# A change to a kernel

A Trainium2 kernel in Tile for eight cores. Each change is traced through the code before it is run; then its result is given, and at the end why.

## The inputs

From the reference program:

~~~python
D_MODEL = 2048
BATCH = 1
SEQ = 512
DEPTH = 1
N_MIXERS = 4
D_FF = 4 * D_MODEL
EPS = 1e-6
NEG = -1e30
FORCE = 1e30
CONV_WIDTH = 31
NSA_HEADS = 16
NSA_HEAD_DIM = D_MODEL // NSA_HEADS
NSA_KV_GROUPS = 4
NSA_HPG = NSA_HEADS // NSA_KV_GROUPS
CMP_BLOCK = 32
CMP_STRIDE = 16
SEL_BLOCK = 64
SEL_TOPK = 16
WINDOW = 512
NSA_Q_CHUNK = 32
POOL_WINDOWS = (2, 4, 8, 16)
POOL_GROUPS = len(POOL_WINDOWS)
POOL_GROUP_DIM = D_MODEL // POOL_GROUPS
MLA_HEADS = 16
MLA_NOPE_DIM = 128
MLA_ROPE_DIM = 64
MLA_V_DIM = 128
MLA_Q_RANK = 512
MLA_KV_RANK = 256
ROPE_THETA = 10000.0
MLA_Q_CHUNK = 128
N_USES = tuple((DEPTH - m + N_MIXERS - 1) // N_MIXERS for m in range(N_MIXERS))
kernel_name = "hybrid_conv_nsa_pool_mla_trunk"
~~~

The reference program's inputs, by name, type and shape, before any split over the cores:

~~~text
x: bfloat16 [1, 512, 2048]
c: bfloat16 [1, 2048]
ada_w: bfloat16 [1, 2048, 12288]
ada_b: bfloat16 [1, 12288]
norm1_g: bfloat16 [1, 2048]
norm2_g: bfloat16 [1, 2048]
mlp_w1: bfloat16 [1, 2048, 8192]
mlp_w2: bfloat16 [1, 8192, 2048]
final_g: bfloat16 [2048]
conv_w_in: bfloat16 [1, 2048, 4096]
conv_b_in: bfloat16 [1, 4096]
conv_w_dw: bfloat16 [1, 31, 2048]
conv_b_dw: bfloat16 [1, 2048]
conv_ln_g: bfloat16 [1, 2048]
conv_ln_b: bfloat16 [1, 2048]
conv_w_out: bfloat16 [1, 2048, 2048]
conv_b_out: bfloat16 [1, 2048]
nsa_w_q: bfloat16 [0, 2048, 2048]
nsa_w_kv_cmp: bfloat16 [0, 2048, 1024]
nsa_w_kv_slc: bfloat16 [0, 2048, 1024]
nsa_w_kv_win: bfloat16 [0, 2048, 1024]
nsa_cmp_pe: bfloat16 [0, 2, 32, 128]
nsa_cmp_w1: bfloat16 [0, 2, 32, 128, 128]
nsa_cmp_w2: bfloat16 [0, 2, 128, 128]
nsa_w_gate: bfloat16 [0, 2048, 48]
nsa_b_gate: bfloat16 [0, 48]
nsa_w_o: bfloat16 [0, 2048, 2048]
pool_w: bfloat16 [0, 4, 512, 512]
pool_b: bfloat16 [0, 2048]
pool_scale: bfloat16 [0, 2048]
mla_w_dq: bfloat16 [0, 2048, 512]
mla_q_norm_g: bfloat16 [0, 512]
mla_w_uq: bfloat16 [0, 512, 3072]
mla_w_dkv: bfloat16 [0, 2048, 320]
mla_kv_norm_g: bfloat16 [0, 256]
mla_w_uk: bfloat16 [0, 256, 2048]
mla_w_uv: bfloat16 [0, 256, 2048]
mla_w_o: bfloat16 [0, 2048, 2048]
~~~

## The kernel

This version passes the check below.

~~~python
import numpy as np
from ml_dtypes import bfloat16 as BF_NP
import concourse.bass as bass
import concourse.tile as tile
from concourse import mybir
CORES = ("core_a", "core_b", "hbm")
BF = mybir.dt.bfloat16
F32 = mybir.dt.float32
AF = mybir.ActivationFunctionType
OP = mybir.AluOpType
AX = mybir.AxisListType
E = mybir.EngineType
T = 512
TC = 256
NCH = T // TC
EPS = 1e-6
XW = 32 + T + 4
def input_shard_spec():
    s = {}
    s["c"] = (None, CORES)
    s["ada_w"] = (None, CORES, None)
    s["norm2_g"] = (None, CORES)
    s["mlp_w1"] = (None, None, CORES)
    s["mlp_w2"] = (None, CORES, None)
    s["final_g"] = (CORES,)
    s["conv_w_dw"] = (None, None, CORES)
    s["conv_b_dw"] = (None, CORES)
    s["conv_ln_g"] = (None, CORES)
    s["conv_ln_b"] = (None, CORES)
    s["conv_w_out"] = (None, None, CORES)
    s["conv_b_out"] = (None, CORES)
    return s
def _table():
    t = np.zeros((128, 192), BF_NP)
    t[:, :128] = np.eye(128)
    for p in range(128):
        t[p, 128 + p % 32] = 1.0
    for j in range(4):
        for m in range(8):
            k = 30 - 4 * m - j
            if k >= 0:
                t[k, 160 + j * 8 + m] = 0.5
    return t
def kernel(tc, ins, outs):
    nc = tc.nc
    out = outs[0]
    x = ins["x"][0]
    sp, act, pool, dve, pe = nc.sync, nc.scalar, nc.gpsimd, nc.vector, nc.tensor
    from contextlib import ExitStack
    es = ExitStack()
    with es:
        sb = es.enter_context(tc.sbuf_pool(name="sb", bufs=1))
        wk = es.enter_context(tc.sbuf_pool(name="wk", bufs=2))
        ps = es.enter_context(tc.psum_pool(name="ps", bufs=4))
        pt = es.enter_context(tc.psum_pool(name="pt", bufs=2))
        es.enter_context(tc.manual_schedule(engines={E.PE, E.Pool, E.SP, E.DVE, E.Activation}))
        def after(later, *earlier):
            for e in earlier:
                tc.add_manual_dep(later.ins, e.ins.name, mybir.DependencyInfo(
                    mybir.DependencyClass.Sync, mybir.DependencyReason.DATA), reason="order of the DMA queues")
        r_ada = sb.tile([128, 2, 8, 16], F32, name="r_ada")
        r_own = sb.tile([128, 8, 6], F32, name="r_own")
        r_g2 = sb.tile([128, 8, 2], F32, name="r_g2")
        r_ln = [sb.tile([128, 8, 4], F32, name=f"r_ln{c}") for c in range(NCH)]
        r_rms = [sb.tile([128, 8, 2], F32, name=f"r_rms{c}") for c in range(NCH)]
        r_vy = [sb.tile([128, 8, 2 * TC], BF, name=f"r_vy{c}") for c in range(NCH)]
        r_zf = [sb.tile([128, 8, 520], BF, name=f"r_zf{c}") for c in range(NCH)]
        shared = [r_ada[:], r_own[:], r_g2[:]] + [t[:] for g in (r_ln, r_rms, r_vy, r_zf) for t in g]
        cc = es.enter_context(tc.collective(replica_groups=[list(range(8))], shared_outs=shared, sems=25))
        sems = iter(cc.sems)
        def gather(dst, src):
            sem = next(sems)
            n = cc.remote_dma_broadcast_einops(dst, src, remote_sem=sem, repeat="R p f -> S p R f")
            cc.wait_inc(sem, n, acquire=[dst])
        def alltoall(dst, src):
            sem = next(sems)
            n = cc.remote_dma_broadcast_einops(dst, src, remote_sem=sem, rearrange="R p S f -> S p R f")
            cc.wait_inc(sem, n, acquire=[dst])
        xall = sb.tile([128, 4, 2048], BF, name="xall", tag="bigA")
        xt = [xall[:, t, :] for t in range(4)]
        ada = ins["ada_w"][0].rearrange("(k p) n -> p k n", p=128)
        adas = {}
        pend = []
        def load(dst, src, gate=None, depth=3):
            ld = sp.dma_start(dst, src)
            if gate is not None:
                after(ld, gate)
            if depth and len(pend) >= depth:
                after(ld, pend[-depth])
            pend.append(ld)
            return ld
        def load_x(t, **kw):
            load(xt[t], x[t * 128:(t + 1) * 128, :], **kw)
        def load_ada(sec, **kw):
            t = sb.tile([128, 2, 2048], BF, name=f"ada{sec}", tag="ada", bufs=3)
            adas[sec] = t
            for k in range(2):
                load(t[:, k, :], ada[:, k, sec * 2048:(sec + 1) * 2048], **kw)
        win = sb.tile([128, 16, 2, 256], BF, name="win", tag="win")
        win_d = ins["conv_w_in"][0].rearrange("(k p) (h n) -> p k h n", p=128, h=2)
        def load_win(k0, k1, **kw):
            for h in range(2):
                load(win[:, k0:k1, h, :], win_d[:, k0:k1, h, bass.ds(pid * 256, 256)], **kw)
        tab = nc.inline_tensor(_table(), name="tab")
        cst = sb.tile([128, 192], BF, name="cst")
        ident = cst[:, 0:128]
        vecc = sb.tile([2, 128], BF, name="vecc")
        vec1 = sb.tile([48, 128], BF, name="vec1")
        wd = sb.tile([31, 256], BF, name="wd")
        vec2 = sb.tile([22, 128], BF, name="vec2")
        row2 = lambda a: a.rearrange("(i p) -> i p", p=128)
        act.dma_start(cst[:], tab[:, :])
        act.dma_start(vecc[:], row2(ins["c"][0]))
        act.preload_act_table(AF.Silu)
        load_ada(1, depth=0)
        load_x(0, depth=0)
        pool.dma_start(vec1[0:16, :], ins["norm1_g"][0].rearrange("(k p) -> k p", p=128))
        pool.dma_start(vec1[16:48, :], ins["ada_b"][0, 0:4096].rearrange("(k p) -> k p", p=128))
        pool.dma_start(wd[:], ins["conv_w_dw"][0])
        pool.dma_start(vec2[0:2, :], row2(ins["norm2_g"][0]))
        pool.dma_start(vec2[6:8, :], row2(ins["conv_b_dw"][0]))
        pool.dma_start(vec2[8:10, :], row2(ins["conv_ln_g"][0]))
        pool.dma_start(vec2[10:12, :], row2(ins["conv_ln_b"][0]))
        pool.dma_start(vec2[12:14, :], row2(ins["conv_b_out"][0]))
        pid = sp.partition_id()
        load_win(0, 2, depth=0)
        ones = sb.tile([128, 1], BF, name="ones")
        dve.memset(ones[:], 1.0 / 2048)
        mhalf = sb.tile([128, 4], F32, name="mhalf")
        dve.memset(mhalf[:], -0.5)
        X = sb.tile([128, 8, XW], BF, name="X", tag="X")
        dve.memset(X[:, :, 0:40], 0.0)
        pc_ = pt.tile([128, 2], BF, name="pc_", tag="sm")
        pe.transpose(pc_[:], vecc[:], cst[0:2, 0:2])
        cs = sb.tile([128, 2], BF, name="cs")
        act.activation(cs[:], pc_[:], AF.Silu)
        p1 = pt.tile([128, 48], BF, name="p1", tag="sm")
        pe.transpose(p1[:], vec1[:], cst[0:48, 0:48])
        v1 = sb.tile([128, 48], F32, name="v1")
        dve.tensor_copy(v1[:], p1[:])
        def ada_cols(dst, sec, first=True):
            for k in range(2):
                for b in range(16):
                    pe.matmul(dst[:, b:b + 1], adas[sec][:, k, b * 128:(b + 1) * 128], cs[:, k:k + 1],
                              start=first and k == 0 and b == 0, stop=k == 1, skip_group_check=True)
        def mod_gather(slot, sec):
            pm = pt.tile([128, 16], F32, name="pm1", tag="sm")
            ada_cols(pm[:], sec)
            t = wk.tile([128, 16], F32, name="s_ada")
            done = dve.tensor_copy(t[:], pm[:])
            gather(r_ada[:, slot, :, :], t[:])
            return done
        def mod_sum(slot, sec):
            m = sb.tile([128, 16], F32, name=f"mod{sec}")
            dve.tensor_reduce(m[:], r_ada[:, slot, :, :].rearrange("p r f -> p f r"), axis=AX.X, op=OP.add)
            dve.tensor_add(m[:], m[:], v1[:, 16 + 16 * sec:32 + 16 * sec])
            return m
        sent = mod_gather(0, 1)
        load_win(2, 4, gate=sent, depth=0)
        load_x(1, depth=0)
        load_win(4, 8, depth=0)
        load_win(8, 12, depth=5)
        load_win(12, 16, depth=5)
        load_ada(0, depth=4)
        load_x(2)
        ssq = sb.tile([128, 4], F32, name="ssq")
        rs1 = sb.tile([128, 4], F32, name="rs1")
        rsb = sb.tile([128, T], F32, name="rsb")
        hT = sb.tile([128, 16, T], BF, name="hT", tag="bigB")
        xoT = sb.tile([128, 2, T], F32, name="xoT")
        a1 = sb.tile([128, 16], F32, name="a1")
        def square_x(t):
            junk = wk.tile([128, 2048], BF, name="junk", tag="o")
            act.activation(junk[:], xt[t], AF.Square, accum_out=ssq[:, t:t + 1])
        def scale_t(dst, pp, k0, n):
            dve.tensor_tensor(dst, pp, a1[:, k0:k0 + n].unsqueeze(2).broadcast_to([128, n, 128]), OP.mult)
        def transpose_x(t, pieces=1, between=None):
            pps = []
            for g in range(2):
                pp = pt.tile([128, 8, 128], BF, name="pp", tag="tp")
                for k in range(8):
                    pe.transpose(pp[:, k, :], xt[t][:, (8 * g + k) * 128:(8 * g + k + 1) * 128], ident)
                pps.append(pp)
            if between:
                between()
            for g in range(2):
                n = 8 // pieces if g == 0 else 8
                for k in range(0, 8, n):
                    scale_t(hT[:, 8 * g + k:8 * g + k + n, t * 128:(t + 1) * 128], pps[g][:, k:k + n, :], 8 * g + k, n)
        def start_scale():
            sc1 = mod_sum(0, 1)
            dve.scalar_tensor_tensor(a1[:], sc1[:], 1.0, v1[:, 0:16], OP.add, OP.mult)
        def row_scale(c):
            ms = wk.tile([128, 2], F32, name="ms")
            dve.tensor_scalar(ms[:], ssq[:, 2 * c:2 * c + 2], 1.0 / 2048, EPS, OP.mult, OP.add)
            pool.tensor_tensor(rs1[:, 2 * c:2 * c + 2], ms[:], mhalf[:, 0:2], OP.pow)
            h = halves(rs1[:, 2 * c:2 * c + 2], 2)
            bc = pt.tile([128, TC], F32, name="bcr", tag="sm")
            for b in range(2):
                bcast(bc[:, b * 128:(b + 1) * 128], h, b)
            act.copy(rsb[:, c * TC:(c + 1) * TC], bc[:])
        def halves(col, n):
            h = wk.tile([128, 2, 4], BF, name="hl")
            dve.tensor_copy(h[:, 0, 0:n], col)
            dve.tensor_sub(h[:, 1, 0:n], col, h[:, 0, 0:n])
            return h
        def bcast(dst, h, b):
            for q in range(2):
                pe.matmul(dst, h[:, q, b:b + 1].broadcast_to([128, 128]), ident, start=q == 0, stop=q == 1)
        wc = sb.tile([128, 64, 32], BF, name="wc")
        def conv_weights():
            pw = pt.tile([128, 64], F32, name="pw", tag="sm")
            for j in range(4):
                for g in range(8):
                    pe.matmul(pw[32 * j:32 * j + 32, 8 * g:8 * g + 8], wd[:, 32 * g:32 * g + 32],
                              cst[0:31, 160 + 8 * j:168 + 8 * j], start=True, stop=True)
            wt = sb.tile([128, 64], F32, name="wt")
            dve.tensor_copy(wt[:], pw[:])
            dve.tensor_tensor(wc[:], cst[:, 128:160].unsqueeze(1).broadcast_to([128, 64, 32]),
                              wt[:].unsqueeze(2).broadcast_to([128, 64, 32]), OP.mult)
        xo = sb.tile([128, 4, 256], BF, name="xo")
        fg = sb.tile([128, 256], BF, name="fg")
        wout = sb.tile([128, 16, 256], BF, name="wout", tag="wout")
        w1 = sb.tile([128, 16, 1024], BF, name="w1")
        w1_d = ins["mlp_w1"][0].rearrange("(k p) n -> p k n", p=128)
        def load_w1(half):
            for q in range(8):
                load(w1[:, 2 * q:2 * q + 2, half * 512:half * 512 + 512],
                     w1_d[:, 2 * q:2 * q + 2, half * 512:half * 512 + 512])
        def w_in_acc():
            return [ps.tile([128, 2, TC], F32, name="acc", tag="mm") for _ in range(2)]
        def w_in(c, acc, ks, b0, b1):
            for k in ks:
                v = hT[:, k, c * TC + b0 * 128:c * TC + b1 * 128]
                for i in range(2):
                    for h in range(2):
                        pe.matmul(acc[i][:, h, b0 * 128:b1 * 128], win[:, k, h, i * 128:i * 128 + 128], v,
                                  start=k == 0 and h == 0 and b0 == 0, stop=k == 15, skip_group_check=True)
        v2 = sb.tile([128, 22], F32, name="v2")
        bin_ = sb.tile([128, 4], F32, name="bin_")
        def c0_bias(sh1):
            s1 = sb.tile([128, 16], BF, name="s1")
            dve.tensor_copy(s1[:], sh1[:])
            pc = pt.tile([128, 4], F32, name="pc", tag="sm")
            for h in range(2):
                for i in range(2):
                    for k in range(16):
                        pe.matmul(pc[:, 2 * h + i:2 * h + i + 1], win[:, k, h, i * 128:i * 128 + 128], s1[:, k:k + 1],
                                  start=k == 0, stop=k == 15)
            dve.tensor_add(bin_[:], pc[:], v2[:, 2:6])
            dve.tensor_scalar_mul(bin_[:, 2:4], bin_[:, 2:4], 0.5)
        def glu_rows(c, acc):
            r = rsb[:, c * TC:(c + 1) * TC]
            gs, vs = [], []
            for i in range(2):
                g = wk.tile([128, TC], F32, name="gg", tag="x1")
                dve.tensor_mul(g[:], acc[i][:, 1, :], r)
                gs.append(g)
                v = wk.tile([128, TC], F32, name="gv", tag="rb")
                dve.tensor_mul(v[:], acc[i][:, 0, :], r)
                vs.append(v)
            return gs, vs
        def glu(c, gs, vs):
            u = wk.tile([128, 2, TC], BF, name="u")
            for i in range(2):
                act.activation(gs[i][:], gs[i][:], AF.Tanh, bias=bin_[:, 2 + i:3 + i], scale=0.5)
                act.activation(vs[i][:], vs[i][:], AF.Identity, bias=bin_[:, i:i + 1])
                dve.scalar_tensor_tensor(u[:, i, :], gs[i][:], 1.0, vs[i][:], OP.add, OP.mult)
            for g in range(4):
                for j in range(4):
                    c0 = 32 + c * TC + j
                    (act.copy if j == 3 else dve.tensor_copy)(X[32 * j:32 * j + 32, g::4, c0:c0 + TC],
                                                              u[32 * g:32 * g + 32, :, :])
        vsend = [sb.tile([128, 2, TC], BF, name=f"vsend{c}") for c in range(NCH)]
        u2s = [sb.tile([128, 2, TC], BF, name=f"u2_{c}") for c in range(NCH)]
        def conv(c):
            sq = wk.tile([128, 2, TC], BF, name="sq")
            for i in range(2):
                cp = pt.tile([128, TC], F32, name="cp", tag="tp")
                for m in range(8):
                    for g in range(4):
                        c0 = 32 + c * TC - 4 * m
                        pe.matmul(cp[32 * g:32 * g + 32, :], wc[:, (4 * i + g) * 8 + m, :],
                                  X[:, 4 * i + g, c0:c0 + TC], start=m == 0, stop=m == 7,
                                  tile_position=(0, 32 * g))
                act.activation(sq[:, i, :], cp[:], AF.Square, bias=v2[:, 6 + i:7 + i])
                dve.tensor_scalar_add(u2s[c][:, i, :], cp[:], v2[:, 6 + i:7 + i])
            return sq
        def ln_stats(c, sq):
            st = pt.tile([128, 4], F32, name="st", tag="sm")
            for f, src in enumerate((u2s[c], sq)):
                for b in range(2):
                    for i in range(2):
                        pe.matmul(st[:, 2 * f + b:2 * f + b + 1], src[:, i, b * 128:(b + 1) * 128], ones[:],
                                  start=i == 0, stop=i == 1)
            ss = wk.tile([128, 4], F32, name="ss")
            dve.tensor_copy(ss[:], st[:])
            gather(r_ln[c][:], ss[:])
        def ln_rows(c):
            t = wk.tile([128, 4], F32, name="lnt")
            dve.tensor_reduce(t[:], r_ln[c][:].rearrange("p r f -> p f r"), axis=AX.X, op=OP.add)
            m2 = wk.tile([128, 2], F32, name="m2")
            dve.tensor_mul(m2[:], t[:, 0:2], t[:, 0:2])
            var = wk.tile([128, 2], F32, name="var")
            dve.scalar_tensor_tensor(var[:], t[:, 2:4], EPS, m2[:], OP.add, OP.subtract)
            rm = wk.tile([128, 4], F32, name="rm")
            pool.tensor_tensor(rm[:, 0:2], var[:], mhalf[:, 0:2], OP.pow)
            dve.tensor_mul(rm[:, 2:4], rm[:, 0:2], t[:, 0:2])
            return halves(rm[:], 4)
        def ln_silu(c, rm):
            bc = pt.tile([128, 2, TC], F32, name="bc", tag="tp")
            for f in range(2):
                for b in range(2):
                    bcast(bc[:, f, b * 128:(b + 1) * 128], rm, 2 * f + b)
            rv = r_vy[c][:].rearrange("p r (i t) -> p r i t", i=2)
            for i in range(2):
                t1 = wk.tile([128, TC], F32, name="t1", tag="t1")
                dve.tensor_mul(t1[:], u2s[c][:, i, :], bc[:, 0, :])
                t2 = wk.tile([128, TC], F32, name="t2", tag="t2")
                dve.tensor_sub(t2[:], t1[:], bc[:, 1, :])
                act.activation(vsend[c][:, i, :], t2[:], AF.Silu, bias=v2[:, 10 + i:11 + i], scale=v2[:, 8 + i:9 + i])
                gather(rv[:, :, i, :], vsend[c][:, i, :])
        own = sb.tile([128, 8], F32, name="own")
        a2 = sb.tile([128, 2], F32, name="a2")
        gb = sb.tile([128, 2], F32, name="gb")
        g2d = sb.tile([128, 2, 128], BF, name="g2d")
        zsend = [sb.tile([128, 2 * (TC + 1)], BF, name=f"zsend{c}") for c in range(NCH)]
        x1b = sb.tile([128, 2, T], BF, name="x1b")
        def own_mods(secs, dst):
            n = len(secs)
            pm = pt.tile([128, n, 16], F32, name="pm2", tag="sm")
            for q, s in enumerate(secs):
                ada_cols(pm[:, q, :], s, q == 0)
            t = sb.tile([128, 8, n, 2], F32, name=f"s_own{n}")
            dve.tensor_copy(t[:], pm[:].rearrange("p s (r i) -> p r s i", i=2))
            alltoall(dst[:], t[:].rearrange("p r s i -> p r (s i)"))
        def own_vectors():
            p2 = pt.tile([128, 64], BF, name="p2", tag="sm")
            pe.transpose(p2[:, 0:22], vec2[:], cst[0:22, 0:22])
            dve.tensor_copy(v2[:], p2[:, 0:22])
        def own_x():
            for i in range(2):
                pp = pt.tile([128, 4, 128], BF, name="ppo", tag="tp")
                for q in range(4):
                    pe.transpose(pp[:, q, :], xo[:, q, i * 128:(i + 1) * 128], ident)
                act.copy(xoT[:, i, :], pp[:].rearrange("p q t -> p (q t)"))
        def own_mods_use():
            o = own[:, 0:6]
            dve.tensor_reduce(o, r_own[:].rearrange("p r f -> p f r"), axis=AX.X, op=OP.add)
            dve.tensor_add(o, o, v2[:, 14:20])
            dve.scalar_tensor_tensor(a2[:], own[:, 4:6], 1.0, v2[:, 0:2], OP.add, OP.mult)
            dve.tensor_mul(gb[:], own[:, 0:2], v2[:, 12:14])
            for i in range(2):
                dve.tensor_copy(zsend[0][:, i * (TC + 1) + TC:i * (TC + 1) + TC + 1], own[:, 2 + i:3 + i])
                dve.tensor_scalar_add(xoT[:, i, :], xoT[:, i, :], gb[:, i:i + 1])
        def g2_use():
            o = own[:, 6:8]
            dve.tensor_reduce(o, r_g2[:].rearrange("p r f -> p f r"), axis=AX.X, op=OP.add)
            dve.tensor_add(o, o, v2[:, 20:22])
            for i in range(2):
                dve.tensor_scalar_mul(g2d[:, i, :], ident, own[:, 6 + i:7 + i])
        def w_out(c):
            W = TC + 1 if c == 0 else TC
            sq = wk.tile([128, 2, TC], BF, name="sq")
            rv = r_vy[c][:].rearrange("p r (i t) -> p r i t", i=2)
            accs = [ps.tile([128, TC], F32, name="acco", tag="mm") for _ in range(2)]
            for kk in range(2):
                for i in range(2):
                    for r in range(8):
                        pe.matmul(accs[i][:], wout[:, 2 * r + kk, i * 128:(i + 1) * 128], rv[:, r, kk, :],
                                  start=kk + r == 0, stop=kk == 1 and r == 7)
            for i in range(2):
                x1 = wk.tile([128, TC], F32, name="x1", tag="x1")
                dve.scalar_tensor_tensor(x1[:], accs[i][:], own[:, i:i + 1], xoT[:, i, c * TC:(c + 1) * TC],
                                         OP.mult, OP.add)
                dve.tensor_scalar_mul(zsend[c][:, i * W:i * W + TC], x1[:], a2[:, i:i + 1])
                gather(r_zf[c][:, :, i * W:i * W + W], zsend[c][:, i * W:i * W + W])
                act.activation(sq[:, i, :], x1[:], AF.Square)
                act.copy(x1b[:, i, c * TC:(c + 1) * TC], x1[:])
            return sq
        def rms_stats(c, sq):
            st = pt.tile([128, 2], F32, name="st2", tag="sm")
            for b in range(2):
                for i in range(2):
                    pe.matmul(st[:, b:b + 1], sq[:, i, b * 128:(b + 1) * 128], ones[:], start=i == 0, stop=i == 1)
            ss = wk.tile([128, 2], F32, name="ss2")
            dve.tensor_copy(ss[:], st[:])
            gather(r_rms[c][:], ss[:])
        def rms_rows(c):
            t = wk.tile([128, 2], F32, name="rmt")
            dve.tensor_reduce(t[:], r_rms[c][:].rearrange("p r f -> p f r"), axis=AX.X, op=OP.add)
            dve.tensor_scalar_add(t[:], t[:], EPS)
            rm = wk.tile([128, 2], F32, name="rm2")
            pool.tensor_tensor(rm[:], t[:], mhalf[:, 0:2], OP.pow)
            return halves(rm[:], 2)
        c1 = sb.tile([128, 8], F32, name="c1")
        hidb = sb.tile([128, 8, T], BF, name="hid", tag="wout")
        late = []
        def mlp1(c, ms):
            W = TC + 1 if c == 0 else TC
            for m in ms:
                acc = ps.tile([128, 512], F32, name="acc1", tag="mm")
                for i in range(2):
                    for r in range(8):
                        pe.matmul(acc[:, 0:W], w1[:, 2 * r + i, m * 128:(m + 1) * 128],
                                  r_zf[c][:, r, i * W:i * W + W], start=i + r == 0, stop=i == 1 and r == 7)
                late.append((c, m, acc))
        def mlp1_rows(c, rm):
            rb = wk.tile([128, TC], F32, name="rb", tag="rb")
            bc = pt.tile([128, TC], F32, name="bc2", tag="tp")
            for b in range(2):
                bcast(bc[:, b * 128:(b + 1) * 128], rm, b)
            act.copy(rb[:], bc[:])
            return rb
        def mlp1_evict(rb):
            for c, m, acc in late:
                if c == 0:
                    dve.tensor_copy(c1[:, m:m + 1], acc[:, TC:TC + 1])
                t1 = wk.tile([128, TC], F32, name="t1", tag="t1")
                dve.tensor_mul(t1[:], acc[:, 0:TC], rb[:])
                t2 = wk.tile([128, TC], F32, name="t2", tag="t2")
                act.activation(t2[:], t1[:], AF.Relu, bias=c1[:, m:m + 1])
                act.activation(hidb[:, m, c * TC:(c + 1) * TC], t2[:], AF.Square)
            late.clear()
        GR = [(0, 256), (256, 128), (384, 128)]
        def y_view(q):
            t0, n = GR[q]
            c, o = t0 // TC, t0 % TC
            return r_vy[c][:, :, 2 * o:2 * o + 2 * n]
        def f_view(q):
            t0, n = GR[q]
            c, b = t0 // TC, (t0 % TC) // 128
            return r_zf[c][:, :, b * 258:b * 258 + 258 * (n // 128)]
        ysend = {}
        w2 = []
        def mlp2(q, part):
            t0, n = GR[q]
            if part == 0:
                ysend[q] = sb.tile([128, 8, 2, n], BF, name=f"ysend{q}", tag=("X", "win", "ys2")[q])
            i = part
            for s in range(8):
                d = 2 * s + i
                acc = ps.tile([128, n], F32, name="acc2", tag="mm")
                for k in range(8):
                    pe.matmul(acc[:], w2[d // 8][:, k, (d % 8) * 128:(d % 8) * 128 + 128], hidb[:, k, t0:t0 + n],
                              start=k == 0, stop=k == 7)
                (dve.tensor_copy if s % 2 else act.copy)(ysend[q][:, s, i, :], acc[:])
            alltoall(y_view(q)[:, :, i * n:i * n + n], ysend[q][:, :, i, :])
        U16 = mybir.dt.uint16
        def reduce_out(q):
            t0, n = GR[q]
            nb = n // 128
            fs = wk.tile([128, 2, 258], BF, name="fs")
            yv = y_view(q).rearrange("p r (i t) -> p r i t", i=2)
            for b in range(nb):
                acc = ps.tile([128, 256], F32, name="accf", tag="mm")
                for i in range(2):
                    o = acc[:, i * 128:(i + 1) * 128]
                    pe.matmul(o, x1b[:, i, t0 + b * 128:t0 + b * 128 + 128], ident, start=True, stop=False)
                    for r in range(8):
                        pe.matmul(o, yv[:, r, i, b * 128:b * 128 + 128], g2d[:, i, :], start=False, stop=r == 7)
                junk = wk.tile([128, 256], BF, name="junk2")
                act.activation(junk[:], acc[:], AF.Square, accum_out=fs[:, b, 256:258].bitcast(F32))
                dve.tensor_mul(fs[:, b, 0:256], acc[:], fg[:])
            gather(f_view(q).bitcast(U16), fs[:, 0:nb, :].rearrange("p b f -> p (b f)").bitcast(U16))
        def store(q):
            t0, n = GR[q]
            for b in range(n // 128):
                v = f_view(q)[:, :, b * 258:b * 258 + 258]
                t = wk.tile([128, 1], F32, name="fst")
                stat = v[:, :, 256:258].bitcast(F32)
                dve.tensor_reduce(t[:], stat.rearrange("p r o -> p (o r)"), axis=AX.X, op=OP.add)
                dve.tensor_scalar(t[:], t[:], 1.0 / 2048, EPS, OP.mult, OP.add)
                rf = wk.tile([128, 1], F32, name="rf")
                pool.tensor_tensor(rf[:], t[:], mhalf[:, 0:1], OP.pow)
                o = wk.tile([128, 8, 256], BF, name="o", tag="o")
                dve.tensor_scalar_mul(o[:], v[:, :, 0:256], rf[:])
                sp.dma_start(out[0, t0 + b * 128:t0 + b * 128 + 128, :], o[:].rearrange("p r f -> p (r f)"))
        pp0 = transpose_x(0, 2, start_scale)
        square_x(0)
        acc0 = w_in_acc()
        w_in(0, acc0, range(0, 4), 0, 1)
        conv_weights()
        square_x(1)
        transpose_x(1)
        w_in(0, acc0, range(0, 4), 1, 2)
        row_scale(0)
        w_in(0, acc0, range(4, 12), 0, 2)
        load_x(3)
        load(xo[:], x.rearrange("(t p) d -> p t d", p=128)[:, :, bass.ds(pid * 256, 256)])
        sp.dma_start(vec2[2:6, :], ins["conv_b_in"][0].rearrange("(h n) -> h n", h=2)[:, bass.ds(pid * 256, 256)]
                     .rearrange("h (i p) -> h i p", p=128))
        sp.dma_start(vec2[14:22, :], ins["ada_b"][0, 4096:].rearrange("(s n) -> s n", s=4)[:, bass.ds(pid * 256, 256)]
                     .rearrange("s (i p) -> s i p", p=128))
        for q in range(4):
            load(wout[:, 4 * q:4 * q + 4, :], ins["conv_w_out"][0].rearrange("(k p) n -> p k n", p=128)[:, 4 * q:4 * q + 4, :])
        load_ada(2)
        load_ada(3)
        w_in(0, acc0, range(12, 16), 0, 2)
        mod_gather(1, 0)
        pool.dma_start(fg[:], ins["final_g"][:].partition_broadcast(128))
        load_ada(4)
        gv0 = glu_rows(0, acc0)
        transpose_x(2)
        square_x(2)
        own_vectors()
        sh1 = mod_sum(1, 0)
        c0_bias(sh1)
        acc1 = w_in_acc()
        w_in(1, acc1, range(0, 16), 0, 1)
        glu(0, *gv0)
        transpose_x(3)
        square_x(3)
        sq0 = conv(0)
        w_in(1, acc1, range(0, 8), 1, 2)
        ln_stats(0, sq0)
        row_scale(1)
        w_in(1, acc1, range(8, 16), 1, 2)
        load_w1(0)
        gv1 = glu_rows(1, acc1)
        rm0 = ln_rows(0)
        ln_silu(0, rm0)
        glu(1, *gv1)
        own_x()
        own_mods([2, 3, 4], r_own)
        sq1 = conv(1)
        own_mods_use()
        load_w1(1)
        sqa = w_out(0)
        ln_stats(1, sq1)
        rm1 = ln_rows(1)
        ln_silu(1, rm1)
        rms_stats(0, sqa)
        load_ada(5)
        w2_d = ins["mlp_w2"][0].rearrange("(k p) n -> p k n", p=128)
        for q in range(2):
            t = sb.tile([128, 8, 1024], BF, name=f"w2_{q}", tag="bigB" if q else "bigA")
            for kk in range(8):
                load(t[:, kk:kk + 1, :], w2_d[:, kk:kk + 1, q * 1024:(q + 1) * 1024])
            w2.append(t)
        mlp1(0, [0, 1])
        rma = rms_rows(0)
        sqb = w_out(1)
        rba = mlp1_rows(0, rma)
        mlp1_evict(rba)
        mlp1(0, [2])
        rms_stats(1, sqb)
        mlp1_evict(rba)
        for m in range(3, 8):
            mlp1(0, [m])
            mlp1_evict(rba)
        rmb = rms_rows(1)
        rbb = mlp1_rows(1, rmb)
        own_mods([5], r_g2)
        for m in range(8):
            mlp1(1, [m])
            mlp1_evict(rbb)
        g2_use()
        mlp2(0, 0)
        mlp2(0, 1)
        mlp2(1, 0)
        reduce_out(0)
        mlp2(1, 1)
        store(0)
        mlp2(2, 0)
        reduce_out(1)
        mlp2(2, 1)
        store(1)
        reduce_out(2)
        store(2)
~~~

## The check

Each version is built for the chip and then run in the instruction-level simulator with its race detector on. The run must end, and the outputs must be finite and agree with the reference within bounds. A version can fail by a data race, a semaphore race, a deadlock, NaN or inf, wrong values, a read of memory that it has not written, or a refusal by the build. The simulator fills memory that was never written with NaN and refuses most reads of bytes that still belong to an earlier tile. Tile gives a tile its slot at its first write; tiles of one tag take their slots in the order in which the code first writes them, while other ready work may be reordered; a deadlock over slots is found when the kernel is built.

## Change 1, to the kernel above

~~~diff
--- before.py
+++ after.py
@@ -95,7 +95,9 @@
             t = sb.tile([128, 2, 2048], BF, name=f"ada{sec}", tag="ada", bufs=3)
             adas[sec] = t
             for k in range(2):
-                load(t[:, k, :], ada[:, k, sec * 2048:(sec + 1) * 2048], **kw)
+                for h in range(1 if sec < 2 else 2):
+                    n = 2048 if sec < 2 else 1024
+                    load(t[:, k, h * n:h * n + n], ada[:, k, sec * 2048 + h * n:sec * 2048 + h * n + n], **kw)
         win = sb.tile([128, 16, 2, 256], BF, name="win", tag="win")
         win_d = ins["conv_w_in"][0].rearrange("(k p) (h n) -> p k h n", p=128, h=2)
         def load_win(k0, k1, **kw):
@@ -109,8 +111,8 @@
         wd = sb.tile([31, 256], BF, name="wd")
         vec2 = sb.tile([22, 128], BF, name="vec2")
         row2 = lambda a: a.rearrange("(i p) -> i p", p=128)
+        act.dma_start(vecc[:], row2(ins["c"][0]))
         act.dma_start(cst[:], tab[:, :])
-        act.dma_start(vecc[:], row2(ins["c"][0]))
         act.preload_act_table(AF.Silu)
         load_ada(1, depth=0)
         load_x(0, depth=0)
@@ -134,10 +136,6 @@
         pe.transpose(pc_[:], vecc[:], cst[0:2, 0:2])
         cs = sb.tile([128, 2], BF, name="cs")
         act.activation(cs[:], pc_[:], AF.Silu)
-        p1 = pt.tile([128, 48], BF, name="p1", tag="sm")
-        pe.transpose(p1[:], vec1[:], cst[0:48, 0:48])
-        v1 = sb.tile([128, 48], F32, name="v1")
-        dve.tensor_copy(v1[:], p1[:])
         def ada_cols(dst, sec, first=True):
             for k in range(2):
                 for b in range(16):
@@ -156,6 +154,10 @@
             dve.tensor_add(m[:], m[:], v1[:, 16 + 16 * sec:32 + 16 * sec])
             return m
         sent = mod_gather(0, 1)
+        p1 = pt.tile([128, 48], BF, name="p1", tag="sm")
+        pe.transpose(p1[:], vec1[:], cst[0:48, 0:48])
+        v1 = sb.tile([128, 48], F32, name="v1")
+        dve.tensor_copy(v1[:], p1[:])
         load_win(2, 4, gate=sent, depth=0)
         load_x(1, depth=0)
         load_win(4, 8, depth=0)
@@ -183,10 +185,13 @@
                 pps.append(pp)
             if between:
                 between()
-            for g in range(2):
-                n = 8 // pieces if g == 0 else 8
-                for k in range(0, 8, n):
-                    scale_t(hT[:, 8 * g + k:8 * g + k + n, t * 128:(t + 1) * 128], pps[g][:, k:k + n, :], 8 * g + k, n)
+            tok = slice(t * 128, (t + 1) * 128)
+            n = 8 // pieces
+            for k in range(0, 8, n):
+                scale_t(hT[:, k:k + n, tok], pps[0][:, k:k + n, :], k, n)
+            scale_t(hT[:, 8:12, tok], pps[1][:, 0:4, :], 8, 4)
+            for k in range(12, 16):
+                act.activation(hT[:, k, tok], pps[1][:, k - 8, :], AF.Copy, scale=a1[:, k:k + 1])
         def start_scale():
             sc1 = mod_sum(0, 1)
             dve.scalar_tensor_tensor(a1[:], sc1[:], 1.0, v1[:, 0:16], OP.add, OP.mult)
@@ -194,7 +199,8 @@
             ms = wk.tile([128, 2], F32, name="ms")
             dve.tensor_scalar(ms[:], ssq[:, 2 * c:2 * c + 2], 1.0 / 2048, EPS, OP.mult, OP.add)
             pool.tensor_tensor(rs1[:, 2 * c:2 * c + 2], ms[:], mhalf[:, 0:2], OP.pow)
-            h = halves(rs1[:, 2 * c:2 * c + 2], 2)
+            return halves(rs1[:, 2 * c:2 * c + 2], 2)
+        def row_bcast(c, h):
             bc = pt.tile([128, TC], F32, name="bcr", tag="sm")
             for b in range(2):
                 bcast(bc[:, b * 128:(b + 1) * 128], h, b)
@@ -249,27 +255,27 @@
                                   start=k == 0, stop=k == 15)
             dve.tensor_add(bin_[:], pc[:], v2[:, 2:6])
             dve.tensor_scalar_mul(bin_[:, 2:4], bin_[:, 2:4], 0.5)
-        def glu_rows(c, acc):
-            r = rsb[:, c * TC:(c + 1) * TC]
+        def glu_rows(c, acc, b):
+            r = rsb[:, c * TC + b * 128:c * TC + b * 128 + 128]
             gs, vs = [], []
             for i in range(2):
-                g = wk.tile([128, TC], F32, name="gg", tag="x1")
-                dve.tensor_mul(g[:], acc[i][:, 1, :], r)
+                g = wk.tile([128, 128], F32, name="gg", bufs=4)
+                dve.tensor_mul(g[:], acc[i][:, 1, b * 128:b * 128 + 128], r)
                 gs.append(g)
-                v = wk.tile([128, TC], F32, name="gv", tag="rb")
-                dve.tensor_mul(v[:], acc[i][:, 0, :], r)
+                v = wk.tile([128, 128], F32, name="gv", bufs=4)
+                dve.tensor_mul(v[:], acc[i][:, 0, b * 128:b * 128 + 128], r)
                 vs.append(v)
             return gs, vs
-        def glu(c, gs, vs):
-            u = wk.tile([128, 2, TC], BF, name="u")
+        def glu(c, b, gs, vs):
+            u = wk.tile([128, 2, 128], BF, name="u")
             for i in range(2):
                 act.activation(gs[i][:], gs[i][:], AF.Tanh, bias=bin_[:, 2 + i:3 + i], scale=0.5)
                 act.activation(vs[i][:], vs[i][:], AF.Identity, bias=bin_[:, i:i + 1])
                 dve.scalar_tensor_tensor(u[:, i, :], gs[i][:], 1.0, vs[i][:], OP.add, OP.mult)
             for g in range(4):
                 for j in range(4):
-                    c0 = 32 + c * TC + j
-                    (act.copy if j == 3 else dve.tensor_copy)(X[32 * j:32 * j + 32, g::4, c0:c0 + TC],
+                    c0 = 32 + c * TC + b * 128 + j
+                    (act.copy if j == 3 and g < 3 else dve.tensor_copy)(X[32 * j:32 * j + 32, g::4, c0:c0 + 128],
                                                               u[32 * g:32 * g + 32, :, :])
         vsend = [sb.tile([128, 2, TC], BF, name=f"vsend{c}") for c in range(NCH)]
         u2s = [sb.tile([128, 2, TC], BF, name=f"u2_{c}") for c in range(NCH)]
@@ -324,8 +330,9 @@
         a2 = sb.tile([128, 2], F32, name="a2")
         gb = sb.tile([128, 2], F32, name="gb")
         g2d = sb.tile([128, 2, 128], BF, name="g2d")
-        zsend = [sb.tile([128, 2 * (TC + 1)], BF, name=f"zsend{c}") for c in range(NCH)]
+        zsend = [sb.tile([128, 2, 2, 129 - c], BF, name=f"zsend{c}") for c in range(NCH)]
         x1b = sb.tile([128, 2, T], BF, name="x1b")
+        dve.memset(zsend[0][:, 1, :, 128:129], 0.0)
         def own_mods(secs, dst):
             n = len(secs)
             pm = pt.tile([128, n, 16], F32, name="pm2", tag="sm")
@@ -351,7 +358,7 @@
             dve.scalar_tensor_tensor(a2[:], own[:, 4:6], 1.0, v2[:, 0:2], OP.add, OP.mult)
             dve.tensor_mul(gb[:], own[:, 0:2], v2[:, 12:14])
             for i in range(2):
-                dve.tensor_copy(zsend[0][:, i * (TC + 1) + TC:i * (TC + 1) + TC + 1], own[:, 2 + i:3 + i])
+                dve.tensor_copy(zsend[0][:, 0, i, 128:129], own[:, 2 + i:3 + i])
                 dve.tensor_scalar_add(xoT[:, i, :], xoT[:, i, :], gb[:, i:i + 1])
         def g2_use():
             o = own[:, 6:8]
@@ -359,25 +366,30 @@
             dve.tensor_add(o, o, v2[:, 20:22])
             for i in range(2):
                 dve.tensor_scalar_mul(g2d[:, i, :], ident, own[:, 6 + i:7 + i])
-        def w_out(c):
-            W = TC + 1 if c == 0 else TC
-            sq = wk.tile([128, 2, TC], BF, name="sq")
+        def z_view(c, b):
+            W = 129 - c
+            return r_zf[c][:, :, b * 2 * W:(b + 1) * 2 * W]
+        def w_out_acc():
+            return [ps.tile([128, TC], F32, name="acco", tag="mm") for _ in range(2)]
+        def w_out(c, accs, kk, b0, b1):
             rv = r_vy[c][:].rearrange("p r (i t) -> p r i t", i=2)
-            accs = [ps.tile([128, TC], F32, name="acco", tag="mm") for _ in range(2)]
-            for kk in range(2):
-                for i in range(2):
-                    for r in range(8):
-                        pe.matmul(accs[i][:], wout[:, 2 * r + kk, i * 128:(i + 1) * 128], rv[:, r, kk, :],
-                                  start=kk + r == 0, stop=kk == 1 and r == 7)
-            for i in range(2):
-                x1 = wk.tile([128, TC], F32, name="x1", tag="x1")
-                dve.scalar_tensor_tensor(x1[:], accs[i][:], own[:, i:i + 1], xoT[:, i, c * TC:(c + 1) * TC],
-                                         OP.mult, OP.add)
-                dve.tensor_scalar_mul(zsend[c][:, i * W:i * W + TC], x1[:], a2[:, i:i + 1])
-                gather(r_zf[c][:, :, i * W:i * W + W], zsend[c][:, i * W:i * W + W])
-                act.activation(sq[:, i, :], x1[:], AF.Square)
-                act.copy(x1b[:, i, c * TC:(c + 1) * TC], x1[:])
-            return sq
+            for i in range(2):
+                for r in range(8):
+                    pe.matmul(accs[i][:, b0 * 128:b1 * 128], wout[:, 2 * r + kk, i * 128:(i + 1) * 128],
+                              rv[:, r, kk, b0 * 128:b1 * 128],
+                              start=kk + r == 0, stop=kk == 1 and r == 7, skip_group_check=True)
+        def residual(c, accs, b, sq):
+            W = 129 - c
+            x1 = wk.tile([128, 2, 128], F32, name="x1")
+            tok = slice(c * TC + b * 128, c * TC + b * 128 + 128)
+            for i in range(2):
+                dve.scalar_tensor_tensor(x1[:, i, :], accs[i][:, b * 128:b * 128 + 128], own[:, i:i + 1],
+                                         xoT[:, i, tok], OP.mult, OP.add)
+            for i in range(2):
+                dve.tensor_scalar_mul(zsend[c][:, b, i, 0:128], x1[:, i, :], a2[:, i:i + 1])
+            gather(z_view(c, b), zsend[c][:, b, :, :].rearrange("p i w -> p (i w)"))
+            act.activation(sq[:, :, b * 128:b * 128 + 128], x1[:], AF.Square)
+            act.copy(x1b[:, :, tok], x1[:])
         def rms_stats(c, sq):
             st = pt.tile([128, 2], F32, name="st2", tag="sm")
             for b in range(2):
@@ -397,13 +409,18 @@
         hidb = sb.tile([128, 8, T], BF, name="hid", tag="wout")
         late = []
         def mlp1(c, ms):
-            W = TC + 1 if c == 0 else TC
-            for m in ms:
-                acc = ps.tile([128, 512], F32, name="acc1", tag="mm")
-                for i in range(2):
-                    for r in range(8):
-                        pe.matmul(acc[:, 0:W], w1[:, 2 * r + i, m * 128:(m + 1) * 128],
-                                  r_zf[c][:, r, i * W:i * W + W], start=i + r == 0, stop=i == 1 and r == 7)
+            W = 129 - c
+            accs = [ps.tile([128, 512], F32, name="acc1", tag="mm") for m in ms]
+            for b in range(2):
+                n = W if b == 0 else 128
+                for m, acc in zip(ms, accs):
+                    zv = z_view(c, b).rearrange("p r (i w) -> p r i w", i=2)
+                    for i in range(2):
+                        for r in range(8):
+                            pe.matmul(acc[:, b * W:b * W + n], w1[:, 2 * r + i, m * 128:(m + 1) * 128],
+                                      zv[:, r, i, 0:n], start=i + r + b == 0, stop=i == 1 and r == 7,
+                                      skip_group_check=True)
+            for m, acc in zip(ms, accs):
                 late.append((c, m, acc))
         def mlp1_rows(c, rm):
             rb = wk.tile([128, TC], F32, name="rb", tag="rb")
@@ -415,9 +432,11 @@
         def mlp1_evict(rb):
             for c, m, acc in late:
                 if c == 0:
-                    dve.tensor_copy(c1[:, m:m + 1], acc[:, TC:TC + 1])
+                    dve.tensor_copy(c1[:, m:m + 1], acc[:, 128:129])
                 t1 = wk.tile([128, TC], F32, name="t1", tag="t1")
-                dve.tensor_mul(t1[:], acc[:, 0:TC], rb[:])
+                dve.tensor_mul(t1[:].rearrange("p (b t) -> p b t", b=2),
+                               acc[:, 0:2 * (129 - c)].rearrange("p (b t) -> p b t", b=2)[:, :, 0:128],
+                               rb[:].rearrange("p (b t) -> p b t", b=2))
                 t2 = wk.tile([128, TC], F32, name="t2", tag="t2")
                 act.activation(t2[:], t1[:], AF.Relu, bias=c1[:, m:m + 1])
                 act.activation(hidb[:, m, c * TC:(c + 1) * TC], t2[:], AF.Square)
@@ -436,7 +455,8 @@
         def mlp2(q, part):
             t0, n = GR[q]
             if part == 0:
-                ysend[q] = sb.tile([128, 8, 2, n], BF, name=f"ysend{q}", tag=("X", "win", "ys2")[q])
+                ysend[q] = sb.tile([128, 8, 2, n], BF, name=f"ysend{q}", tag=("X", "win", "ada")[q],
+                                   bufs=(1, 1, 3)[q])
             i = part
             for s in range(8):
                 d = 2 * s + i
@@ -476,58 +496,71 @@
                 o = wk.tile([128, 8, 256], BF, name="o", tag="o")
                 dve.tensor_scalar_mul(o[:], v[:, :, 0:256], rf[:])
                 sp.dma_start(out[0, t0 + b * 128:t0 + b * 128 + 128, :], o[:].rearrange("p r f -> p (r f)"))
-        pp0 = transpose_x(0, 2, start_scale)
         square_x(0)
+        transpose_x(0, 2, start_scale)
         acc0 = w_in_acc()
         w_in(0, acc0, range(0, 4), 0, 1)
+        square_x(1)
+        transpose_x(1, 2)
         conv_weights()
-        square_x(1)
-        transpose_x(1)
         w_in(0, acc0, range(0, 4), 1, 2)
-        row_scale(0)
-        w_in(0, acc0, range(4, 12), 0, 2)
+        w_in(0, acc0, range(4, 8), 0, 2)
+        rs = row_scale(0)
+        w_in(0, acc0, range(8, 12), 0, 2)
+        row_bcast(0, rs)
         load_x(3)
-        load(xo[:], x.rearrange("(t p) d -> p t d", p=128)[:, :, bass.ds(pid * 256, 256)])
-        sp.dma_start(vec2[2:6, :], ins["conv_b_in"][0].rearrange("(h n) -> h n", h=2)[:, bass.ds(pid * 256, 256)]
-                     .rearrange("h (i p) -> h i p", p=128))
-        sp.dma_start(vec2[14:22, :], ins["ada_b"][0, 4096:].rearrange("(s n) -> s n", s=4)[:, bass.ds(pid * 256, 256)]
-                     .rearrange("s (i p) -> s i p", p=128))
+        square_x(2)
+        sent = mod_gather(1, 0)
+        own_vecs = [sp.dma_start(vec2[2:6, :], ins["conv_b_in"][0].rearrange("(h n) -> h n", h=2)
+                                 [:, bass.ds(pid * 256, 256)].rearrange("h (i p) -> h i p", p=128)),
+                    sp.dma_start(vec2[14:22, :], ins["ada_b"][0, 4096:].rearrange("(s n) -> s n", s=4)
+                                 [:, bass.ds(pid * 256, 256)].rearrange("s (i p) -> s i p", p=128))]
+        load(xo[:], x.rearrange("(t p) d -> p t d", p=128)[:, :, bass.ds(pid * 256, 256)], gate=sent)
         for q in range(4):
             load(wout[:, 4 * q:4 * q + 4, :], ins["conv_w_out"][0].rearrange("(k p) n -> p k n", p=128)[:, 4 * q:4 * q + 4, :])
         load_ada(2)
         load_ada(3)
         w_in(0, acc0, range(12, 16), 0, 2)
-        mod_gather(1, 0)
         pool.dma_start(fg[:], ins["final_g"][:].partition_broadcast(128))
         load_ada(4)
-        gv0 = glu_rows(0, acc0)
-        transpose_x(2)
-        square_x(2)
+        gv0 = glu_rows(0, acc0, 0)
+        gv1 = glu_rows(0, acc0, 1)
+        transpose_x(2, 2)
+        square_x(3)
         own_vectors()
         sh1 = mod_sum(1, 0)
         c0_bias(sh1)
         acc1 = w_in_acc()
-        w_in(1, acc1, range(0, 16), 0, 1)
-        glu(0, *gv0)
+        w_in(1, acc1, range(0, 8), 0, 1)
         transpose_x(3)
-        square_x(3)
+        w_in(1, acc1, range(8, 16), 0, 1)
+        rs = row_scale(1)
+        glu(0, 0, *gv0)
+        glu(0, 1, *gv1)
+        w_in(1, acc1, range(0, 8), 1, 2)
+        row_bcast(1, rs)
         sq0 = conv(0)
-        w_in(1, acc1, range(0, 8), 1, 2)
+        gv2 = glu_rows(1, acc1, 0)
+        w_in(1, acc1, range(8, 16), 1, 2)
         ln_stats(0, sq0)
-        row_scale(1)
-        w_in(1, acc1, range(8, 16), 1, 2)
         load_w1(0)
-        gv1 = glu_rows(1, acc1)
+        glu(1, 0, *gv2)
+        own_x()
+        own_mods([2, 3, 4], r_own)
+        gv3 = glu_rows(1, acc1, 1)
         rm0 = ln_rows(0)
         ln_silu(0, rm0)
-        glu(1, *gv1)
-        own_x()
-        own_mods([2, 3, 4], r_own)
+        glu(1, 1, *gv3)
+        own_mods_use()
         sq1 = conv(1)
-        own_mods_use()
         load_w1(1)
-        sqa = w_out(0)
+        acco = w_out_acc()
+        w_out(0, acco, 0, 0, 2)
         ln_stats(1, sq1)
+        sqa = wk.tile([128, 2, TC], BF, name="sq")
+        for b in range(2):
+            w_out(0, acco, 1, b, b + 1)
+            residual(0, acco, b, sqa)
         rm1 = ln_rows(1)
         ln_silu(1, rm1)
         rms_stats(0, sqa)
@@ -540,7 +573,12 @@
             w2.append(t)
         mlp1(0, [0, 1])
         rma = rms_rows(0)
-        sqb = w_out(1)
+        acco = w_out_acc()
+        w_out(1, acco, 0, 0, 2)
+        sqb = wk.tile([128, 2, TC], BF, name="sq")
+        for b in range(2):
+            w_out(1, acco, 1, b, b + 1)
+            residual(1, acco, b, sqb)
         rba = mlp1_rows(0, rma)
         mlp1_evict(rba)
         mlp1(0, [2])
@@ -549,7 +587,8 @@
         for m in range(3, 8):
             mlp1(0, [m])
             mlp1_evict(rba)
-        rmb = rms_rows(1)
+            if m == 5:
+                rmb = rms_rows(1)
         rbb = mlp1_rows(1, rmb)
         own_mods([5], r_g2)
         for m in range(8):
~~~

### Trace

1. Hunks in order:
   - `load_ada`: two half-loads per k for sec ≥ 2.
   - The `vecc` and `cst` DMAs swap on ACT.
   - `p1` (tag "sm") and `v1` move after `mod_gather(0, 1)`.
   - `transpose_x`: hT blocks 12–15 evicted by ACT from the "tp" bank.
   - `row_scale` split; `row_bcast` new.
   - `glu_rows`/`glu` work per 128 tokens; tags gg, gv with bufs=4.
   - `zsend` reshaped, with a DVE memset.
   - `w_out` split into `w_out_acc`, `w_out` and `residual`; `z_view` new.
   - `mlp1` and its evict use two blocks of W = 129 − c.
   - `ysend[2]` moves to tag "ada".
   - The main sequence is reordered, `xo` gated on the second `sent`, and `rms_rows(1)` moved to m == 5.

2. Are `sems=25` still enough? mod_gather 2, ln_stats 2, ln_silu 4, own_mods 2, residual 2 chunks × 2 blocks = 4, rms_stats 2, mlp2 6, reduce_out 3: the sum is 25. `next(sems)` never runs out, and no semaphore serves two transfers.

3. `load_ada(2)`: h=0 covers 4096..5119, h=1 covers 5120..6143, filling t columns 0..1023 and 1024..2047. Sections 0 and 1 keep one 2048 piece. Every byte is written before `ada_cols`.

4. `v1` is read by `mod_sum` and `start_scale`, first called in `transpose_x(0, 2, start_scale)`, after the moved copy. "sm" order is now pc_, pm1, p1, pw, bcr, pm1, p2, pc, bcr, st, pm2, st, st2, st2, pm2, and each is evicted right after its matmuls. Two slots suffice.

5. `transpose_x`: pps[1] blocks 0–3 go to hT 8–11 on DVE, and `pps[1][:, k - 8, :]` for k=12..15 reads blocks 4–7 on ACT. `scale=a1[:, k:k + 1]` is an fp32 [128,1] operand; the Trainium skill's page on ScalarE activation LUTs allows scale as a per-partition pointer, and ACT reads bf16 PSUM legally. Do ACT and DVE collide in that bank? Tile serializes any same-bank pair of two engines within a tensor, reads included. Since `conv` also has ACT and DVE read one `cp`, this dependence is not new in kind. DVE writes a1 in `between`, before either eviction.

6. Does ACT order stall? square_x(0) needs x0; the four copies then need a1, hence the gather of slot 0, sent by every core before. square_x(1) needs x1, issued on SP independently. No loop forms.

7. SP gate: `load(xo[:], ..., gate=sent)` waits for the DVE copy in `mod_gather(1, 0)`. Its PE predecessors use win k<12, x0, x1 and ada0, all issued earlier on SP; square_x(2) needs x2, also earlier. load_x(3) and both vec2 loads precede the gate. `load_ada(4)` takes ada0's slot, released by that same mod_gather, already in the code. No cycle.

8. Row scales: `row_scale(0)` follows squares 0 and 1; `row_bcast(0, rs)` precedes `glu_rows(0, ...)`. For chunk 1, squares 2 and 3 precede `row_scale(1)`, and `row_bcast(1, rs)` precedes gv2. "hl" runs rs0, rs1, rm0, rm1, rma, rmb; each is broadcast before its slot's next use.

9. gg/gv: gv0 and gv1 fill four slots of each tag. gv2 first writes after glu(0, 0) and glu(0, 1); gv3 takes gv1's slots, already freed. X: glu(0, 0) j=3 writes 35..162, glu(0, 1) 163..290, glu(1, 0) 291..418, glu(1, 1) 419..546, inside XW=548. conv(0) reads 4..287: columns below 32+j are zeros from the memset, the rest comes from the first two calls. conv(1) reads 260..543, after glu(1, 1).

10. acc1: only k=0, h=0, b0=0 has start, clearing each bank once; later columns find clear bits and overwrite, as the skill's PSUM page describes for disjoint columns. gv2 reads b=0 columns while the b=1 group is half done. Can PE write the bank during that DVE read? The tensor's bank tracking orders `w_in(1, acc1, range(8, 16), 1, 2)` behind it, and the bits survive a DVE read.

11. `w_out`: kk=0 runs over 256 columns with start at r=0; kk=1 adds per block. residual b=0 reads between the kk=1 blocks, ordered likewise. sq slots: sq0, sq1, then sqa in sq0's after `ln_stats(0, sq0)`, sqb in sq1's after `ln_stats(1, sq1)`. Both blocks of sqa are written before `rms_stats(0, sqa)`.

12. z layout, c=0: z_view covers 0..257 and 258..515 of 520; c=1 covers 0..255 and 256..511. The shift column `zsend[0][:, 0, i, 128:129]` is filled in `own_mods_use`, before residual. Is the block 1 pad sent unwritten? `dve.memset(zsend[0][:, 1, :, 128:129], 0.0)` closes that.

13. `mlp1` c=0: b=0 writes 0..128 with one start, b=1 writes 129..256 on clear bits. Column 257 stays unwritten; the evict takes `[:, :, 0:128]` of 2×129, that is 0..127 and 129..256, with the bias from 128. c=1 uses 0..127 and 128..255. Shapes agree.

14. "mm" slots: acc0, acc1, acco(0), mlp1 m=0,1, then acco(1) in acco(0)'s slots after residual(0). mlp1 m=2 comes after the evict. hidb, tag "wout", is first written after all of w_out(1). No slot cycle.

15. Remote overwrites: y into r_vy[0] needs hidb on the sender, hence rms statistics from every core, sent after residual(0) consumed both w_out blocks. f into r_zf needs y from every core, hence their mlp1. The new blocks keep these chains.

16. `ysend[2]`, 4 KiB, is the seventh "ada" tile, after ada 1, 0, 2, 3, 4, 5; it takes ada3's slot, freed by `own_mods([2, 3, 4])`. Space: +2 KiB each for gg and gv beside x1 and rb, −1 KiB for u, −4 KiB for ys2, so no net growth. `own_mods_use` before conv(1) has its `alltoall` sent just earlier by all cores. rmb at m == 5 follows `rms_stats(1, sqb)`.

17. Weighing: no fault found. The riskiest access is the shared read of pps[1] by ACT and DVE, closed by Tile's same-bank ordering; next is the unwritten accumulator column 257, closed by `[:, :, 0:128]`. Some doubt remains over the builder's acceptance of a pointer scale with `AF.Copy`. The version should pass.

Verdict before the run: it passes the check (chance of passing: 86 in 100).

### Result

The version passed the check.

## Why change 1 passed

A near version read memory that it had not written, or went out of bounds:

~~~text
concourse.bass_interp.WorkerFailure: Worker process crashed during simulation: 1 (exit code 1), 2 (exit code 1), 4 (exit code 1), 5 (exit code 1), 6 (exit code 1), 7 (exit code 1), 8 (exit code 1)
Worker 1 raised RuntimeError: Attempt to read data for sbuf tensor zsend0_233 (id: 53) accessed memory that's partially uninitialized
(The other workers' errors are in this exception's `raised`, and on stderr.)
~~~

From that version to this one:

~~~diff
--- before.py
+++ after.py
@@ -333,4 +333,5 @@
         zsend = [sb.tile([128, 2, 2, 129 - c], BF, name=f"zsend{c}") for c in range(NCH)]
         x1b = sb.tile([128, 2, T], BF, name="x1b")
+        dve.memset(zsend[0][:, 1, :, 128:129], 0.0)
         def own_mods(secs, dst):
             n = len(secs)
~~~

The new `zsend` layout gives each 128-token block of chunk 0 a 129th column, `zsend = [sb.tile([128, 2, 2, 129 - c], ...)`. Only block 0's is filled with data, by `dve.tensor_copy(zsend[0][:, 0, i, 128:129], own[:, 2 + i:3 + i])`. `residual` writes columns 0 to 127 and then sends the whole block: `gather(z_view(c, b), zsend[c][:, b, :, :].rearrange("p i w -> p (i w)"))`, 2 × 129 = 258 elements per partition. In block 1 two of the 258 have no other writer.

The line `dve.memset(zsend[0][:, 1, :, 128:129], 0.0)` writes exactly those two. The near version differs by that line alone, and its message names `zsend0_233` as "partially uninitialized"; the reader is likely the block 1 send, since block 0 is complete. The rule comes from the check and the message: a transfer reads every byte of its source, even if no receiver uses it. Here none does: `mlp1` takes `n = W if b == 0 else 128`. Chunk 1 has W = 128 and no pad.

The same care holds in PSUM: accumulator column 257 is never written, and the evict stops short of it with `[:, :, 0:128]`.

On a chip. No chip run of this version is shown, and a pass in the simulator leaves that open.

The trace in hindsight. The forecast was right. Step 12 decided it: it asked whether the block 1 pad is sent unwritten and closed that with the memset, the very line whose absence made the near version fail. Step 13 closed the PSUM counterpart. Step 17 ranked other accesses as riskiest and left the pad out of its weighing.

The count of 25 semaphores in step 2 recounts correctly, as does the X range 35 to 546 in step 9. Step 16's "no net growth" holds too: gg and gv add 2 KiB each, `x1` and `rb` keep their 2 KiB each, `u` falls by 1 KiB and ys2 by 4 KiB, so the net is about −1 KiB per partition.

The result settles step 17's doubt about a pointer scale with `AF.Copy`.

To carry over. When a send buffer is re-laid out so that each block carries an extra column that only some blocks fill, check that every element of each whole-block send has a writer before the send, even elements that no receiver reads.
